# Earlier y splitting on the vector engine: staging buffers moved in the phase 1 layout, later store waits, new ring schedule and last merge order

A Trainium2 kernel in raw Bass, reviewed for correctness before it was run.

## The reference

~~~python
import math
import jax, jax.numpy as jnp
from jax import lax
import numpy as np
D_MODEL = 2048
BATCH = 1
SEQ = 512
DEPTH = 1
A_HEADS = 8
A_HEAD_DIM = 64
A_WIDTH = A_HEADS * 2 * A_HEAD_DIM
B_HEADS = 8
B_HEAD_DIM = 128
B_WIDTH = B_HEADS * B_HEAD_DIM
B_GROUPS = ((128, 1), (512, 4), (2048, 16))
C_WIDTH = 1024
C_CONV = 3
N_BRANCH = 3
Q_BLOCK = 128
N_ALIBI = A_HEADS + len(B_GROUPS) * B_HEADS
RMS_EPS = 1e-6
SPLIT_SIZES = ([A_WIDTH] * 4
               + [B_WIDTH] * (3 * len(B_GROUPS))
               + [B_WIDTH]
               + [C_WIDTH] * 4
               + [N_BRANCH * D_MODEL])
N_IN = int(sum(SPLIT_SIZES))
SPLIT_POINTS = [int(v) for v in np.cumsum(SPLIT_SIZES)[:-1]]
kernel_name = "hybrid_diffattn_dilated_shortconv_gated_merge"
def _rmsnorm(x, g):
    xf = x.astype(jnp.float32)
    y = xf * lax.rsqrt(jnp.mean(xf * xf, axis=-1, keepdims=True) + RMS_EPS)
    return (y * g.astype(jnp.float32)).astype(x.dtype)
def _alibi_slopes(n):
    return jnp.asarray(2.0 ** (-8.0 * np.arange(1, n + 1) / n), dtype=jnp.float32)
def _diff_attention(q, k, v, lam, slopes):
    bsz, seq = q.shape[:2]
    nb = seq // Q_BLOCK
    q = q.reshape(bsz, nb, Q_BLOCK, A_HEADS, 2, A_HEAD_DIM).transpose(1, 0, 2, 3, 4, 5)
    k = k.reshape(bsz, seq, A_HEADS, 2, A_HEAD_DIM)
    v = v.reshape(bsz, seq, A_HEADS, 2 * A_HEAD_DIM)
    kpos = jnp.arange(seq)
    scale = A_HEAD_DIM ** -0.5
    def one_block(args):
        qb, i = args
        s = jnp.einsum('bqhmd,bkhmd->bhmqk', qb, k, preferred_element_type=jnp.float32) * scale
        dist = (i * Q_BLOCK + jnp.arange(Q_BLOCK))[:, None] - kpos[None, :]
        s = s - slopes[:, None, None, None] * dist.astype(jnp.float32)
        s = jnp.where(dist >= 0, s, -jnp.inf)
        p = jax.nn.softmax(s, axis=-1)
        p = p[:, :, 0] - lam * p[:, :, 1]
        return jnp.einsum('bhqk,bkhe->bqhe', p.astype(v.dtype), v)
    o = lax.map(one_block, (q, jnp.arange(nb)))
    return o.transpose(1, 0, 2, 3, 4).reshape(bsz, seq, A_HEADS, 2 * A_HEAD_DIM)
def _dilated_group(q, k, v, dilation, n_offsets, slopes):
    bsz, seq, nh, hd = q.shape
    sub = seq // dilation
    nb = -(-sub // Q_BLOCK)
    subp = nb * Q_BLOCK
    def to_sub(t):
        t = t.reshape(bsz, sub, dilation, nh, hd).transpose(0, 2, 1, 3, 4)
        return jnp.pad(t, ((0, 0), (0, 0), (0, subp - sub), (0, 0), (0, 0)))
    def band(t):
        t = jnp.pad(to_sub(t), ((0, 0), (0, 0), (Q_BLOCK, 0), (0, 0), (0, 0)))
        t = t.reshape(bsz, dilation, nb + 1, Q_BLOCK, nh, hd)
        return jnp.concatenate([t[:, :, :-1], t[:, :, 1:]], axis=3)
    qs = to_sub(q).reshape(bsz, dilation, nb, Q_BLOCK, nh, hd)
    kb, vb = band(k), band(v)
    s = jnp.einsum('brnqhd,brnkhd->brnhqk', qs, kb,
                   preferred_element_type=jnp.float32) * (hd ** -0.5)
    qi = jnp.arange(Q_BLOCK)[:, None]
    ki = jnp.arange(2 * Q_BLOCK)[None, :]
    off = Q_BLOCK + qi - ki
    key_idx = (jnp.arange(nb)[:, None, None] - 1) * Q_BLOCK + ki
    valid = (off >= 0) & (off <= n_offsets) & (key_idx >= 0)
    s = s - slopes[:, None, None] * (off * dilation).astype(jnp.float32)
    s = jnp.where(valid[:, None], s, -jnp.inf)
    lse = jax.nn.logsumexp(s, axis=-1, keepdims=True)
    p = jnp.exp(s - lse)
    o = jnp.einsum('brnhqk,brnkhd->brnqhd', p.astype(v.dtype), vb)
    o = o.reshape(bsz, dilation, subp, nh, hd)[:, :, :sub]
    o = o.transpose(0, 2, 1, 3, 4).reshape(bsz, seq, nh, hd)
    lse = lse[..., 0].transpose(0, 1, 2, 4, 3).reshape(bsz, dilation, subp, nh)[:, :, :sub]
    lse = lse.transpose(0, 2, 1, 3).reshape(bsz, seq, nh)
    return o, lse
def setup_inputs(seed: int = 0) -> dict:
    key = jax.random.key(seed)
    ks = jax.random.split(key, 16)
    f32 = jnp.float32
    nrm = lambda k, shape, s: (jax.random.normal(k, shape, f32) * s).astype(f32)
    return {
        "x": nrm(ks[0], (BATCH, SEQ, D_MODEL), 1.0),
        "norm_g": 1.0 + nrm(ks[1], (DEPTH, D_MODEL), 0.02),
        "w_in": nrm(ks[2], (DEPTH, D_MODEL, N_IN), D_MODEL ** -0.5),
        "gate_b": nrm(ks[3], (DEPTH, N_BRANCH * D_MODEL), 0.02),
        "lambda_q1": nrm(ks[4], (DEPTH, A_HEAD_DIM), 0.1),
        "lambda_k1": nrm(ks[5], (DEPTH, A_HEAD_DIM), 0.1),
        "lambda_q2": nrm(ks[6], (DEPTH, A_HEAD_DIM), 0.1),
        "lambda_k2": nrm(ks[7], (DEPTH, A_HEAD_DIM), 0.1),
        "subln_g": 1.0 + nrm(ks[8], (DEPTH, 2 * A_HEAD_DIM), 0.02),
        "conv_w": nrm(ks[9], (DEPTH, C_CONV, C_WIDTH), C_CONV ** -0.5),
        "w_branch_a": nrm(ks[10], (DEPTH, A_WIDTH, D_MODEL), A_WIDTH ** -0.5),
        "w_branch_b": nrm(ks[11], (DEPTH, B_WIDTH, D_MODEL), B_WIDTH ** -0.5),
        "w_branch_c": nrm(ks[12], (DEPTH, C_WIDTH, D_MODEL), C_WIDTH ** -0.5),
        "w_out": nrm(ks[13], (DEPTH, D_MODEL, D_MODEL), D_MODEL ** -0.5),
        "final_g": 1.0 + nrm(ks[14], (D_MODEL,), 0.02),
    }
def reference(x, norm_g, w_in, gate_b, lambda_q1, lambda_k1, lambda_q2, lambda_k2,
              subln_g, conv_w, w_branch_a, w_branch_b, w_branch_c, w_out, final_g):
    bsz, seq, _ = x.shape
    slopes = _alibi_slopes(N_ALIBI)
    slopes_a = slopes[:A_HEADS]
    n_g = len(B_GROUPS)
    for l in range(DEPTH):
        h = _rmsnorm(x, norm_g[l])
        proj = jnp.einsum('bsd,df->bsf', h, w_in[l])
        parts = jnp.split(proj, SPLIT_POINTS, axis=-1)
        aq, ak, av, az = parts[0:4]
        b_qkv = parts[4:4 + 3 * n_g]
        bz = parts[4 + 3 * n_g]
        cb, cc, cx, cz = parts[5 + 3 * n_g:9 + 3 * n_g]
        gates = jax.nn.sigmoid(parts[9 + 3 * n_g] + gate_b[l]).reshape(bsz, seq, N_BRANCH, D_MODEL)
        lam_init = 0.8 - 0.6 * math.exp(-0.3 * l)
        lam = (jnp.exp(jnp.sum(lambda_q1[l] * lambda_k1[l]).astype(jnp.float32))
               - jnp.exp(jnp.sum(lambda_q2[l] * lambda_k2[l]).astype(jnp.float32)) + lam_init)
        oa = _diff_attention(aq, ak, av, lam, slopes_a)
        oa = (_rmsnorm(oa, subln_g[l]) * (1.0 - lam_init)).reshape(bsz, seq, A_WIDTH)
        ya = oa * jax.nn.silu(az)
        outs, lses = [], []
        for g, (window, dil) in enumerate(B_GROUPS):
            q, k, v = [t.reshape(bsz, seq, B_HEADS, B_HEAD_DIM) for t in b_qkv[3 * g:3 * g + 3]]
            o, lse = _dilated_group(q, k, v, dil, window // dil,
                                    slopes[A_HEADS + g * B_HEADS:A_HEADS + (g + 1) * B_HEADS])
            outs.append(o)
            lses.append(lse)
        wgt = jax.nn.softmax(jnp.stack(lses, axis=0), axis=0)
        ob = jnp.sum(wgt[..., None].astype(x.dtype) * jnp.stack(outs, axis=0), axis=0)
        yb = ob.reshape(bsz, seq, B_WIDTH) * jax.nn.silu(bz)
        u = jnp.pad(cc * cx, ((0, 0), (C_CONV - 1, 0), (0, 0)))
        conv = sum(conv_w[l][j] * u[:, j:j + seq] for j in range(C_CONV))
        yc = cb * conv * jax.nn.silu(cz)
        merged = (gates[:, :, 0] * jnp.einsum('bsw,wd->bsd', ya, w_branch_a[l])
                  + gates[:, :, 1] * jnp.einsum('bsw,wd->bsd', yb, w_branch_b[l])
                  + gates[:, :, 2] * jnp.einsum('bsw,wd->bsd', yc, w_branch_c[l]))
        x = x + jnp.einsum('bsd,de->bse', merged, w_out[l])
    return _rmsnorm(x, final_g)
_drawn_inputs = setup_inputs
def setup_inputs(seed=0):
    import zlib
    import numpy as np
    out = dict(_drawn_inputs(seed))
    spreads = {}
    factors = {'norm_g': 3.526,
     'gate_b': 8.0,
     'lambda_q1': 2.884,
     'lambda_k1': 7.938,
     'lambda_q2': 8.0,
     'lambda_k2': 3.275,
     'subln_g': 8.0,
     'final_g': 2.784}
    for name, (base, spread) in spreads.items():
        noise = np.random.default_rng([zlib.crc32(name.encode()), seed]).standard_normal(out[name].shape)
        drawn = base * np.exp(spread * noise) if base else spread * noise
        out[name] = __import__('jax').numpy.asarray(drawn.astype(out[name].dtype))
    for name, factor in factors.items():
        out[name] = (out[name] * factor).astype(out[name].dtype)
    return out
~~~

## The kernel before

This version passed the check below.

Parts that the change does not touch are left out, as marked.

~~~python
import math
from contextlib import ExitStack
import concourse.bass as bass
from concourse import mybir
P = 128
D = 2048
T = 512
KT = D // P
HEADS = 8
HU = 8 * P
RING = 3
NBLK1, NBLK2, NBLK3 = 18, 6, 16
NHU1, NHU2 = 36, 9
W1 = HEADS * NHU1
W2 = KT * NHU2
W3 = 2 * NBLK3
LAM_INIT = 0.8 - 0.6 * math.exp(-0.3 * 0)
EPS = 1e-6
FAR = 1e30
SCALE_A = 64 ** -0.5
SCALE_B = 128 ** -0.5
C_MA, C_M0, C_M12, C_ID, C_ONE, C_SL = 0, 512, 512 + 515, 1283, 1283 + 128, 1283 + 256
C_END = C_SL + 4 * HEADS
S_G, S_GB, S_SUB, S_CONV, S_FG = 0, 16, 64, 65, 89
S_END = 105
Y_ITEMS = [2, 2, 2, 1, 2, 1, 1, 1, 0]
M_ITEMS = [0, 0, 0, 0, 2, 2, 2, 2, 0]
N_Y, N_M = 12, 8
AQ, AK, AV, AZ, Q0, K0, Q1, K1, Q2, K2, V0, V1, V2, BZ, CB, CC, CX, CZ = range(NBLK1)
def first_merged_ring():
    ticks, y = [], 0
    for t in range(NHU2):
        items = [("y", y + m) for m in range(Y_ITEMS[t])]
        y += Y_ITEMS[t]
        ticks.append(items + [("w", W1 + RING + t)])
    return ticks
def last_merged_ring():
    ticks, m = [], 0
    for t in range(NHU2):
        ticks.append([("w", W1 + (KT - 1) * NHU2 + RING + t)] + [("m", m + x) for x in range(M_ITEMS[t])])
        m += M_ITEMS[t]
    return ticks
R_FIRST = W1 + RING
R_LAST = W1 + N_Y + (KT - 1) * NHU2 + RING
PLACE = {x: R_FIRST + n for n, x in enumerate(x for tick in first_merged_ring() for x in tick)}
PLACE |= {x: R_LAST + n for n, x in enumerate(x for tick in last_merged_ring() for x in tick)}
R_OUT = R_LAST + NHU2 + N_M
SPLIT = [AQ, AK, Q0, K0]
STAGED = SPLIT + [AV, V0, V1, V2]
TURN_P, TURN_V = [5, 8, 11, 14], [7, 10, 13]
TURN_SPLIT = [0, 1, 2, 3, 4, 5, 7, 8, 11, 14]
SPLIT_AT = (0, 8, 10)
FIRST_UNITS = [(0, 0), (1, 0), (0, 1), (1, 1)]
X_LOADS = [(0, 1), (1, 1)] + [(k, 2) for k in range(2, KT, 2)]
SQ_VECTOR, SQ_SCALAR = [9, 10], list(range(11, KT))
SQ_POOL = [k for k in range(KT) if k not in SQ_VECTOR + SQ_SCALAR]
X_ADDS = len(SQ_VECTOR + SQ_SCALAR)
BY_POOL = [3, 7, 11, 15]
BY_VECTOR = [k for k in range(KT) if k not in BY_POOL]
def program(nc, wst, x_t, cols_d, lam_d, const_d, out_d):
    f32, f32r = mybir.dt.float32, mybir.dt.float32r
    ALU, ACT, AX = mybir.AluOpType, mybir.ActivationFunctionType, mybir.AxisListType
    y_dram = nc.dram_tensor("y_dram", (3 * HEADS, P, T), f32, kind="Internal").ap()
    m_dram = nc.dram_tensor("m_dram", (KT, P, T), f32, kind="Internal").ap()
    with ExitStack() as ctx:
        def sb_in(c):
            return lambda name, shape, dt=f32: c.enter_context(nc.sbuf_tensor(name, shape, dt))
        def sem(name):
            return ctx.enter_context(nc.semaphore(name))
        sb = sb_in(ctx)
        act_hi, act_lo = sb("act_hi", [P, KT, T], f32r), sb("act_lo", [P, KT, T], f32r)
        raw = [sb(f"raw{i}", [P, HU]) for i in range(RING)]
        w_hi = [sb(f"w_hi{i}", [P, HU], f32r) for i in range(RING)]
        w_lo = [sb(f"w_lo{i}", [P, HU], f32r) for i in range(RING)]
        rstd = sb("rstd", [P, T])
        cols = sb("cols", [P, S_END])
        eps = sb("eps", [P, 1])
        lam_col = sb("lam_col", [P, 1])
        gsub = sb("gsub", [P, 1])
        ones = sb("ones", [P, P])
        ident = sb("ident", [P, P])
        with ExitStack() as c1:
            s1 = sb_in(c1)
            masks = s1("masks", [P, C_ID])
            slopes = s1("slopes", [P, 4 * HEADS])
            slope = s1("slope", [P, 4])
            taps = s1("taps", [P, 3])
            lam_in = s1("lam_in", [1, 4 * 64])
            lam_w = s1("lam_w", [1, 2 * 64])
            lam_s = s1("lam_s", [1, 8])
            nmax, sums, rsum = s1("nmax", [P, 2]), s1("sums", [P, 2]), s1("rsum", [P, 2])
            small_words = C_ID + 4 * HEADS + 7 + 6 * 64 + 8 + 6 + 64
            stage = [s1(f"stage{n}", [P, T]) for n in range(2)]
            z = s1("z", [P, T])
            cb, cc, cx = s1("cb", [P, T]), s1("cc", [P, T]), s1("cx", [P, T])
            blk = {b: stage[b % 2] for b in STAGED} | {AZ: z, BZ: z, CZ: z, CB: cb, CC: cc, CX: cx}
            for b in (Q1, K1, Q2, K2):
                blk[b] = s1(f"qk{b}", [P, T])
            qk_hi = {b: s1(f"qk_hi{b}", [P, T], f32r) for b in SPLIT}
            qk_lo = {b: s1(f"qk_lo{b}", [P, T], f32r) for b in SPLIT}
            v_hi, v_lo = s1("v_hi", [P, 4, P], f32r), s1("v_lo", [P, 4, P], f32r)
            v_g = {g: s1(f"v_g{g}", [P, 4, P]) for g in (1, 2)}
            pt_hi, pt_lo = s1("pt_hi", [P, 16 * P], f32r), s1("pt_lo", [P, 16 * P], f32r)
            pt_g = s1("pt_g", [P, 2, 4, P])
            sq_hi, sq_lo = s1("sq_hi", [P, T], f32r), s1("sq_lo", [P, T], f32r)
            ones_r = s1("ones_r", [P, P], f32r)
            th, tmp_a, o_a = s1("th", [P, T]), s1("tmp_a", [P, T]), s1("o_a", [P, T])
            sq_a, inv_a = th, tmp_a
            sc, pr = s1("sc", [P, 2 * T]), s1("pr", [P, 6 * P])
            y_a, y_b = s1("y_a", [P, T]), s1("y_b", [P, T])
            y_c = y_b
            u = s1("u", [P, T + 2])
            sc_a = sc[:, :].rearrange("p (m q) -> p m q", m=2)
            pt_a = [t[:, :].rearrange("p (n q) -> p n q", n=4) for t in (pt_hi, pt_lo)]
            pt_b = [t[:, :].rearrange("p (n c b) -> p n c b", n=4, c=4) for t in (pt_hi, pt_lo)]
        with ExitStack() as c0:
            s0 = sb_in(c0)
            s0("below", [P, small_words])
            x_raw = s0("x_raw", [P, KT, T])
            xacc, xacc_pool = s0("xacc", [P, T]), s0("xacc_pool", [P, T])
        with ExitStack() as c2:
            s2 = sb_in(c2)
            gate = [s2(f"gate{b}", [P, T]) for b in range(3)]
            merged = s2("merged", [P, T])
            y_hi, y_lo = s2("y_hi", [P, 3 * HEADS, T], f32r), s2("y_lo", [P, 3 * HEADS, T], f32r)
        with ExitStack() as c3:
            s3 = sb_in(c3)
            s3("kept", [P, 4 * T])
            res = s3("res", [P, KT, T])
            rsq = [s3(f"rsq{i}", [P, T]) for i in range(RING)]
            racc = s3("racc", [P, T])
            frstd = s3("frstd", [P, T])
            fcol = s3("fcol", [P, 4])
        pb = [ctx.enter_context(nc.psum_tensor(f"proj{i}", [P, T], f32)) for i in range(RING)]
        sc_ps = [ctx.enter_context(nc.psum_tensor(f"sc_ps{i}", [P, T], f32)) for i in range(2)]
        tr_ps = [ctx.enter_context(nc.psum_tensor(f"tr_ps{i}", [P, T], f32)) for i in range(2)]
        o_ps = ctx.enter_context(nc.psum_tensor("o_ps", [P, T], f32))
        cols_in, lam_ones_in, const_in = sem("cols_in"), sem("lam_ones_in"), sem("const_in")
        x_in = [sem(f"x_in{i}") for i in range(len(X_LOADS))]
        res_in = sem("res_in")
        raw_in = [sem(f"raw_in{i}") for i in range(RING)]
        y_stored = [sem(f"y_stored{b}") for b in range(3)]
        m_stored = sem("m_stored")
        out_stored = sem("out_stored")
        hi_done, lo_done, pe_used = sem("hi_done"), sem("lo_done"), sem("pe_used")
        evac_done = sem("evac_done")
        xh_done, xl_done = sem("xh_done"), sem("xl_done")
        xsq_done, xacc_add, ss_done, std_done = sem("xsq_done"), sem("xacc_add"), sem("ss_done"), sem("std_done")
        pool_sq, pool_add = sem("pool_sq"), sem("pool_add")
        sq_split = sem("sq_split")
        qh_done, ql_done, t_hi = sem("qh_done"), sem("ql_done"), sem("t_hi")
        m15_hi, m15_lo = sem("m15_hi"), sem("m15_lo")
        lam_sum, lam_exp, lam_set, lam_bc = sem("lam_sum"), sem("lam_exp"), sem("lam_set"), sem("lam_bc")
        s_ready, s_free = sem("s_ready"), sem("s_free")
        t_ready, t_free = sem("t_ready"), sem("t_free")
        o_ready, o_free = sem("o_ready"), sem("o_free")
        biased, exp_done, p_ready = sem("biased"), sem("exp_done"), sem("p_ready")
        th_ready, sq_ready, sd_ready, y_ready = sem("th_ready"), sem("sq_ready"), sem("sd_ready"), sem("y_ready")
        gate_done, m_ready = sem("gate_done"), sem("m_ready")
        rsq_done, racc_done, rg_done = sem("rsq_done"), sem("racc_done"), sem("rg_done")
        fcol_done, frstd_ps, frstd_done, fin_ready = sem("fcol_done"), sem("frstd_ps"), sem("frstd_done"), sem("fin_ready")
        fin_pool = sem("fin_pool")
        dve_step = sem("dve_step")
        block = ctx.enter_context(nc.Block())
        def natural(ap):
            return ap
        def by_class(ap):
            return ap.rearrange("p (b c) -> p c b", c=4)
        def as_class(ap):
            return ap.rearrange("p (c b) -> p c b", c=4)
        @block.sync
        def _(sp):
            def load_w(slot, n):
                src = wst[n, :, :] if isinstance(n, int) else wst[bass.ds(n, 1), :, :].rearrange("o p f -> p (o f)")
                sp.dma_start(raw[slot][:, :], src).then_inc(raw_in[slot], 16)
            def load_pair(slot, dram, item):
                sp.dma_start(raw[slot][:, :].rearrange("p (t q) -> p t q", t=2),
                             dram[2 * item:2 * item + 2, :, :].rearrange("t p q -> p t q")).then_inc(raw_in[slot], 16)
            sp.dma_start(cols[:, :], cols_d).then_inc(cols_in, 16)
            for g, (k, n) in enumerate(X_LOADS):
                if k in SPLIT_AT:
                    load_w(SPLIT_AT.index(k), SPLIT_AT.index(k))
                sp.dma_start(x_raw[:, k:k + n, :], x_t[k:k + n, :, :].rearrange("k p t -> p k t")).then_inc(x_in[g], 16)
            sp.dma_start(masks[:, :], const_d[:, 0:C_ID]).then_inc(const_in, 16)
            sp.dma_start(ident[:, :], const_d[:, C_ID:C_ID + P]).then_inc(const_in, 16)
            sp.dma_start(slopes[:, :], const_d[:, C_SL:C_END]).then_inc(const_in, 16)
            with sp.Fori(1, W1 // RING + 1) as i:
                for s in range(RING):
                    sp.wait_ge(lo_done, RING * i + s - RING + 1)
                    load_w(s, RING * i + s)
            for b in range(2):
                sp.wait_ge(y_stored[b], 16 * (HEADS + 1))
            r = W1 + RING
            for kind, n in [x for tick in first_merged_ring() for x in tick]:
                sp.wait_ge(lo_done, r - RING + 1)
                if kind == "y":
                    if n == N_Y - 1:
                        sp.wait_ge(y_stored[2], 16 * (HEADS + 1))
                    load_pair(r % RING, y_dram, n)
                else:
                    load_w(r % RING, n)
                r += 1
            n0 = W1 + NHU2 + RING
            with sp.Fori(0, (KT - 2) * NHU2 // RING) as i:
                for s in range(RING):
                    sp.wait_ge(lo_done, RING * i + (r + s - RING + 1))
                    load_w((r + s) % RING, RING * i + (n0 + s))
            r += (KT - 2) * NHU2
            for kind, n in [x for tick in last_merged_ring() for x in tick]:
                sp.wait_ge(lo_done, r - RING + 1)
                if kind == "m" and n < N_M - 1:
                    sp.wait_ge(m_stored, 16 * (2 * n + 3))
                    load_pair(r % RING, m_dram, n)
                elif kind == "m":
                    sp.wait_ge(m_stored, 16 * KT)
                    sp.dma_start(raw[r % RING][:, 0:T], m_dram[KT - 2, :, :]).then_inc(raw_in[r % RING], 16)
                else:
                    load_w(r % RING, n)
                r += 1
            n0 = W1 + W2 + RING
            left = W3 - RING
            with sp.Fori(0, left // RING) as i:
                for s in range(RING):
                    sp.wait_ge(lo_done, RING * i + (r + s - RING + 1))
                    load_w((r + s) % RING, RING * i + (n0 + s))
            for s in range(left - left % RING, left):
                sp.wait_ge(lo_done, r + s - RING + 1)
                load_w((r + s) % RING, n0 + s)
            for n, k in enumerate(BY_POOL):
                sp.wait_ge(fin_pool, n + 1)
                sp.dma_start(out_d[k, :, :], res[:, k, :]).then_inc(out_stored, 16)
            sp.wait_ge(out_stored, 16 * KT)
        @block.gpsimd
        def _(pool):
            for n, k in enumerate(SQ_POOL):
                pool.wait_ge(xl_done, k + 1)
                dst = xacc_pool[:, :] if n == 0 else x_raw[:, k, :]
                nc.gpsimd.tensor_tensor(dst, x_raw[:, k, :], x_raw[:, k, :], ALU.mult).then_inc(pool_sq, 1)
                if n:
                    pool.wait_ge(pool_sq, n + 1)
                    if n > 1:
                        pool.wait_ge(pool_add, n - 1)
                    nc.gpsimd.tensor_tensor(xacc_pool[:, :], xacc_pool[:, :], x_raw[:, k, :], ALU.add).then_inc(pool_add, 1)
            pool.wait_ge(rsq_done, 1)
            nc.gpsimd.tensor_copy(racc[:, :], rsq[0][:, :]).then_inc(racc_done, 1)
            def add_squares(m, s):
                pool.wait_ge(rsq_done, 3 * m + (2 + s))
                pool.wait_ge(racc_done, 3 * m + (1 + s))
                nc.gpsimd.tensor_tensor(racc[:, :], racc[:, :], rsq[(1 + s) % RING][:, :], ALU.add).then_inc(racc_done, 1)
            with pool.Fori(0, 4) as m:
                for s in range(3):
# ... lines 252 to 258 left out
        def _(pe):
# ... lines 260 to 381 left out
            blocks(0, 2)
            with pe.Fori(1, HEADS) as i:
                blocks(i, 0)
            def merge_block(evac, ready, y_needed=(0, 0, 0)):
# ... lines 386 to 390 left out
                for b in range(3):
# ... lines 392 to 395 left out
                    multiply(b, (6 + b) % RING, y_hi, y_lo, 8 * b, True, True)
            evac0 = NBLK1 * HEADS
            merge_block(evac0, [W1 + t + 1 if t < RING else PLACE["w", W1 + t] + 1 for t in range(NHU2)],
                        [PLACE["y", 4 * b + 3] + 1 for b in range(3)])
            with pe.Fori(1, KT - 1) as j:
                merge_block(NBLK2 * j + evac0, [NHU2 * j + (W1 + N_Y + t + 1) for t in range(NHU2)])
            n_last = W1 + (KT - 1) * NHU2
            merge_block(NBLK2 * (KT - 1) + evac0,
                        [n_last + N_Y + t + 1 if t < RING else PLACE["w", n_last + t] + 1 for t in range(NHU2)])
            evac0 += NBLK2 * KT
            n0 = W1 + W2
# ... lines 407 to 436 left out
        def _(act):
# ... lines 438 to 440 left out
            for b in range(3):
                act.sem_inc(y_stored[b], 16)
            act.sem_inc(m_stored, 16)
            def split_hi(slot_raw, slot_w, used, loads):
# ... lines 445 to 489 left out
            def store_y(i, b, tile):
                act.dma_start(y_dram[bass.ds(i + HEADS * b, 1), :, :].rearrange("o p q -> p (o q)"), tile[:, :]).then_inc(y_stored[b], 16)
            def head(i):
                fresh = isinstance(i, int)
                for w in range(NBLK1):
# ... lines 495 to 528 left out
                    if w == 9:
                        act.wait_ge(y_ready, 2 * i + 1)
                        store_y(i, 0, y_a)
                    if w == 15:
                        act.wait_ge(o_free, 2 * i + 3)
                        store_y(i, 1, y_b)
                    if w == CZ:
                        act.wait_ge(y_ready, 2 * i + 2)
                        store_y(i, 2, y_c)
            head(0)
            with act.Fori(1, HEADS) as i:
                head(i)
            def tanh_gate(done, b, col):
                act.wait_ge(evac_done, done)
                nc.scalar.activation(gate[b][:, :], gate[b][:, :], ACT.Tanh, scale=0.5, bias=col).then_inc(gate_done, 1)
            evac0 = NBLK1 * HEADS + RING
            r = W1 + RING
            for t, tick in enumerate(first_merged_ring()):
# ... lines 547 to 590 left out
            def square_out(evac, k, s, rounds):
# ... lines 592 to 601 left out
                nc.scalar.activation(x_k, x_k, ACT.Copy, scale=g_k).then_inc(rg_done, 1)
            evac1 = NBLK1 * HEADS + NBLK2 * KT + RING
            for t in range(2):
                a, b = r + t, n + t
# ... lines 606 to 627 left out
        def _(dve):
# ... lines 629 to 714 left out
                end.then_inc(s_free, 1)
                dve.wait_ge(s_free, 9 * i + (q + 2))
                link(nc.vector.reduce_max(rsum[:, :], sc_a[:, :, 0:n], AX.X))
                ts(nmax[:, :], rsum[:, :], -SCALE_A, None, ALU.mult).then_inc(biased, 1)
            def norm_a(i, q):
                n = P * (q + 1)
                dve.wait_ge(exp_done, 8 * i + (q + 1))
                link(nc.vector.reciprocal(rsum[:, :], sums[:, :]))
                link(tt(rsum[:, 1:2], rsum[:, 1:2], lam_col[:, :], ALU.mult))
                link(ts(tmp_a[:, 0:n], sc_a[:, 1, 0:n], rsum[:, 1:2], None, ALU.mult))
                stt(pr[:, 0:n], sc_a[:, 0, 0:n], rsum[:, 0:1], tmp_a[:, 0:n], ALU.mult, ALU.subtract).then_inc(p_ready, 1)
            def bias_b(i, c):
                dve.wait_ge(s_ready, 9 * i + (6 + c))
                if c:
                    dve.wait_ge(p_ready, 8 * i + (4 + c))
                m0 = C_M0 + 3 - c
                stt(sc[:, 0:T], masks[:, m0:m0 + T], slope[:, 1:2], sc_ps[0][:, :], ALU.mult, ALU.add)
                for g in (1, 2):
                    end = stt(sc[:, (3 + g) * P:(4 + g) * P], masks[:, C_M12 + (g - 1) * P:C_M12 + g * P],
                              slope[:, 1 + g:2 + g], sc_ps[1][:, (g - 1) * P:g * P], ALU.mult, ALU.add)
                end.then_inc(s_free, 1)
                dve.wait_ge(s_free, 9 * i + (7 + c))
                link(nc.vector.reduce_max(rsum[:, 0:1], sc[:, 0:6 * P], AX.X))
                ts(nmax[:, 0:1], rsum[:, 0:1], -SCALE_B, None, ALU.mult).then_inc(biased, 1)
            def norm_b(i, c):
                dve.wait_ge(exp_done, 8 * i + (5 + c))
                link(nc.vector.reciprocal(rsum[:, 0:1], sums[:, 0:1]))
                ts(pr[:, :], sc[:, 0:6 * P], rsum[:, 0:1], None, ALU.mult).then_inc(p_ready, 1)
            def turned(i, idx, hi_part, dst, n):
                dve.wait_ge(t_hi, len(TURN_SPLIT) * i + (TURN_SPLIT.index(idx) + 1))
                tt(dst, tr_ps[idx % 2][:, 0:n * P].rearrange("p (n q) -> p n q", n=n), hi_part.bitcast(f32),
                   ALU.subtract).then_inc(t_free, 1)
            def turned_whole(i, idx, dst, n):
                dve.wait_ge(t_ready, 16 * i + (idx + 1))
                nc.vector.tensor_copy(dst, tr_ps[idx % 2][:, 0:n * P].rearrange("p (n q) -> p n q", n=n)).then_inc(t_free, 1)
            def split_block(i, w):
                dve.wait_ge(qh_done, len(SPLIT) * i + (SPLIT.index(w) + 1))
                tt(qk_lo[w][:, :], blk[w][:, :], qk_hi[w][:, :].bitcast(f32), ALU.subtract).then_inc(ql_done, 1)
            def silu(i, idx, w):
                dve.wait_ge(th_ready, 3 * i + (idx + 1))
                link(stt(blk[w][:, :], th[:, :], 1.0, blk[w][:, :], ALU.add, ALU.mult))
            def head(i):
                fresh = isinstance(i, int)
                link(nc.vector.tensor_copy(slope[:, :], slopes[:, bass.ds(4 * i, 4)]))
                link(nc.vector.tensor_copy(taps[:, :], cols[:, bass.ds(3 * i + S_CONV, 3)]))
                for w in range(NBLK1):
                    if 3 <= w < 7:
                        norm_a(i, w - 3)
                    if 11 <= w < 15:
                        norm_b(i, w - 11)
                    if not (fresh and w < 2):
                        split_1(i, 2 * w)
                    if fresh and w == 0:
                        split_1(i, 1)
                        split_1(i, 2)
                        reciprocal_root()
                    if w == 4:
                        silu(i, 0, AZ)
                    if w == 12:
                        turned(i, TURN_V[0], v_hi[:, :, :], v_lo[:, :, :], 4)
                    if w in (13, 14):
                        turned_whole(i, TURN_V[w - 12], v_g[w - 12][:, :, :], 4)
                    if w == 14:
                        silu(i, 1, BZ)
                    if w == 9:
                        dve.wait_ge(sd_ready, i + 1)
                        link(nc.vector.reciprocal(inv_a[:, :], inv_a[:, :]))
                        link(stt(o_a[:, :], o_a[:, :], gsub[:, :], inv_a[:, :], ALU.mult, ALU.mult))
                        dve.wait_ge(y_stored[0], 16 * i + 16)
                        stt(y_a[:, :], o_a[:, :], 0.5, blk[AZ][:, :], ALU.mult, ALU.mult).then_inc(y_ready, 1)
                    scale_block(i, w)
                    if not (fresh and w == 0):
                        split_1(i, 2 * w + 1)
                    if w in SPLIT:
                        split_block(i, w)
                    if 2 <= w < 6:
                        bias_a(i, w - 2)
                    if 10 <= w < 14:
                        bias_b(i, w - 10)
                    if w == 3:
                        turned(i, 0, v_hi[:, :, :], v_lo[:, :, :], 4)
                    if 3 <= w < 7:
                        q = w - 3
                        turned(i, 1 + q, *[t[:, 0:q + 1, q * P:(q + 1) * P] for t in pt_a], q + 1)
                    if 11 <= w < 15:
                        c = w - 11
                        turned(i, TURN_P[c], *[t[:, :, c, :] for t in pt_b], 4)
                        turned_whole(i, TURN_P[c] + 1, pt_g[:, :, c, :], 2)
                    if w == 7:
                        dve.wait_ge(o_ready, 2 * i + 1)
                        nc.vector.tensor_copy(o_a[:, :], o_ps[:, :]).then_inc(o_free, 1)
                        dve.wait_ge(sq_ready, i + 1)
                        tt(sq_lo[:, :], sq_a[:, :], sq_hi[:, :].bitcast(f32), ALU.subtract).then_inc(sq_split, 1)
                    if w == 8:
                        dve.wait_ge(s_ready, 9 * i + 5)
                        ts(sq_a[:, :], sc_ps[0][:, :], 1.0 / P, EPS, ALU.mult, ALU.add).then_inc(s_free, 1)
                    if w == 15:
                        dve.wait_ge(o_ready, 2 * i + 2)
                        dve.wait_ge(y_stored[1], 16 * i + 16)
                        dve.wait_ge(y_stored[2], 16 * i + 16)
                        stt(y_b[:, :].rearrange("p (b c) -> p b c", c=4), o_ps[:, :].rearrange("p (c b) -> p b c", c=4), 0.5,
                            blk[BZ][:, :].rearrange("p (b c) -> p b c", c=4), ALU.mult, ALU.mult).then_inc(o_free, 1)
                    if w == CX:
                        dve.wait_ge(evac_done, NBLK1 * i + (RING + CX + 1))
                        link(tt(u[:, 2:T + 2], blk[CC][:, :], blk[CX][:, :], ALU.mult))
                        link(ts(blk[CC][:, :], u[:, 2:T + 2], taps[:, 2:3], None, ALU.mult))
                        link(stt(blk[CC][:, :], u[:, 1:T + 1], taps[:, 1:2], blk[CC][:, :], ALU.mult, ALU.add))
                        link(stt(blk[CC][:, :], u[:, 0:T], taps[:, 0:1], blk[CC][:, :], ALU.mult, ALU.add))
                        link(tt(blk[CC][:, :], blk[CC][:, :], blk[CB][:, :], ALU.mult))
                    if w == CZ:
                        silu(i, 2, CZ)
                        dve.wait_ge(y_stored[2], 16 * i + 16)
                        dve.wait_ge(y_stored[1], 16 * i + 32)
                        stt(y_c[:, :], blk[CC][:, :], 0.5, blk[CZ][:, :], ALU.mult, ALU.mult).then_inc(y_ready, 1)
            dve.wait_ge(const_in, 16 * 3)
            before = steps["n"]
            head(0)
            links = steps["n"] - before - 1
            with dve.Fori(1, HEADS) as i:
                enter(i - 1, links)
                head(i)
                leave(HEADS - 1)
            def merge(j, t, used, gates):
                if t in (1, 3, 5):
                    b = t // 2
                    dve.wait_ge(pe_used, used)
                    tt(gate[b][:, :], pb[b][:, :], rstd[:, :], ALU.mult).then_inc(evac_done, 1)
                if t >= 6:
                    b = t - 6
                    dve.wait_ge(pe_used, used)
                    dve.wait_ge(gate_done, gates)
                    stt(gate[b][:, :], gate[b][:, :], 1.0, pb[b][:, :], ALU.add, ALU.mult).then_inc(evac_done, 1)
                    if b == 1:
                        dve.wait_ge(evac_done, NBLK2 * j + (NBLK1 * HEADS + RING + 5))
                        link(tt(gate[0][:, :], gate[0][:, :], gate[1][:, :], ALU.add))
                    if b == 2:
                        dve.wait_ge(evac_done, NBLK2 * j + (NBLK1 * HEADS + RING + 6))
                        dve.wait_ge(m_stored, 16 * j + 16)
                        tt(merged[:, :], gate[0][:, :], gate[2][:, :], ALU.add).then_inc(m_ready, 1)
            n_last = W1 + (KT - 1) * NHU2
            for b in range(3):
                dve.wait_ge(y_stored[b], 16 * (HEADS + 1))
            r = W1 + RING
            for t, tick in enumerate(first_merged_ring()):
                for kind, n in tick:
                    if kind == "y":
                        split_lo_pair(r % RING, y_lo, y_hi, n, r + 1)
                    else:
                        split_lo(r % RING, n % RING, r + 1)
                    r += 1
                merge(0, t, W1 + RING + t + 1, 3)
            with dve.Fori(1, KT - 1) as j:
                enter(j - 1, 1)
                for t in range(NHU2):
                    split_lo(t % RING, t % RING, NHU2 * j + (W1 + N_Y + RING + t + 1))
                    merge(j, t, NHU2 * j + (W1 + RING + t + 1), 3 * j + 3)
                leave(KT - 2)
            r = R_LAST
            for t, tick in enumerate(last_merged_ring()):
                for kind, n in tick:
                    if kind == "w":
                        split_lo(r % RING, n % RING, r + 1)
                    elif n < N_M - 1:
                        split_lo_pair(r % RING, act_lo, act_hi, n, r + 1)
                    else:
                        dve.wait_ge(hi_done, r + 1)
                        tt(act_lo[:, KT - 2, :], raw[r % RING][:, 0:T], act_hi[:, KT - 2, :].bitcast(f32),
                           ALU.subtract).then_inc(lo_done, 1)
                    r += 1
                merge(KT - 1, t, n_last + RING + t + 1, 3 * KT)
            dve.wait_ge(m15_hi, 1)
            tt(act_lo[:, KT - 1, :], merged[:, :], act_hi[:, KT - 1, :].bitcast(f32), ALU.subtract).then_inc(m15_lo, 1)
            r, n = R_OUT, W1 + W2 + RING
            def add_residual(used, bank, blk_i):
                dve.wait_ge(pe_used, used)
                x_i = res[:, blk_i, :] if isinstance(blk_i, int) else res[:, bass.ds(blk_i, 1), :].rearrange("p o q -> p (o q)")
                stt(x_i, pb[bank][:, :], 0.5, x_i, ALU.mult, ALU.add).then_inc(evac_done, 1)
            for t in range(2):
                split_lo((r + t) % RING, (n + t) % RING, r + t + 1)
            dve.wait_ge(res_in, 16)
            add_residual(n + 2, 0, 0)
            def out_round(m, splits):
                for s in range(3):
                    for half in range(2):
                        t = 2 * s + half
                        if t < splits:
                            split_lo((r + 2 + t) % RING, (n + 2 + t) % RING, 6 * m + (r + 2 + t + 1))
                    add_residual(6 * m + (n + 2 + 2 * s + 2), (1 + s) % RING, 3 * m + (1 + s))
            with dve.Fori(0, 4) as m:
                out_round(m, 6)
            out_round(4, 3)
            dve.wait_ge(std_done, 2)
            nc.vector.reciprocal(fcol[:, :], fcol[:, :]).then_inc(fcol_done, 1)
            dve.wait_ge(frstd_done, 1)
            for k in BY_VECTOR:
                tt(res[:, k, :], res[:, k, :], frstd[:, :], ALU.mult).then_inc(fin_ready, 1)
def kernel(**inputs):
    import numpy as np
    import concourse.bacc as bacc
    from concourse.bass_utils import run_bass_kernel_spmd
    def get(name):
        return np.ascontiguousarray(inputs[name])
    const = np.zeros((P, C_END), np.float32)
    p = np.arange(P)[:, None]
    dist = p + (T - P) - np.arange(T)[None, :]
    const[:, C_MA:C_MA + T] = np.where(dist >= 0, dist, FAR)
    dist = 4 * p + 3 - np.arange(515)[None, :]
    const[:, C_M0:C_M0 + 515] = np.where((dist >= 0) & (dist <= 128), dist, FAR)
    dist = 4 * (p - np.arange(P)[None, :])
    const[:, C_M12:C_M12 + P] = np.where(dist >= 0, dist, FAR)
    const[:, C_M12 + P:C_M12 + 2 * P] = np.where((dist >= 0) & (dist % 16 == 0), dist, FAR)
    const[:, C_ID:C_ID + P] = np.eye(P)
    const[:, C_ONE:C_ONE + P] = 1.0
    slopes = 2.0 ** (-8.0 * np.arange(1, 4 * HEADS + 1) / (4 * HEADS))
    for h in range(HEADS):
        const[:, C_SL + 4 * h] = -slopes[h] / SCALE_A
        for g in range(3):
            const[:, C_SL + 4 * h + 1 + g] = -slopes[HEADS + g * HEADS + h] / SCALE_B
    def units(w, half):
        return w[half * 8 * P:(half + 1) * 8 * P].reshape(8, P, -1, P).transpose(2, 1, 0, 3).reshape(-1, P, HU)
    w_in = get("w_in")[0]
    wi = [units(w_in, half) for half in range(2)]
    wb = [units(get(f"w_branch_{x}")[0], 0) for x in "abc"]
    wo = [units(get("w_out")[0], half) for half in range(2)]
    nb = HEADS
    order = [0, nb, 2 * nb, 3 * nb]
    b0 = 4 * nb
    order += [b0, b0 + nb, b0 + 3 * nb, b0 + 4 * nb, b0 + 6 * nb, b0 + 7 * nb]
    order += [b0 + 2 * nb, b0 + 5 * nb, b0 + 8 * nb, b0 + 9 * nb]
    c0 = b0 + 10 * nb
    order += [c0, c0 + nb, c0 + 2 * nb, c0 + 3 * nb]
    g0 = c0 + 4 * nb
    wst = np.empty((W1 + W2 + W3, P, HU), np.float32)
    n = 0
    for h in range(HEADS):
        for b in order:
            for half in range(2):
                wst[n] = wi[half][b + h]
                n += 1
    for n_first, (w, half) in enumerate(FIRST_UNITS):
        wst[n_first] = wi[half][order[w]]
    for j in range(KT):
        for b in range(3):
            for half in range(2):
                wst[n] = wi[half][g0 + b * KT + j]
                n += 1
        for b in range(3):
            wst[n] = wb[b][j]
            n += 1
    for j in range(NBLK3):
        for half in range(2):
            wst[n] = wo[half][j]
            n += 1
    x_t = np.ascontiguousarray(get("x")[0].T).reshape(KT, P, T)
    cols = np.concatenate([
        get("norm_g")[0].reshape(KT, P).T,
        get("gate_b")[0].reshape(3, KT, P).transpose(2, 1, 0).reshape(P, 48),
        get("subln_g")[0].reshape(P, 1),
        get("conv_w")[0].reshape(3, HEADS, P).transpose(2, 1, 0).reshape(P, 24),
        get("final_g").reshape(KT, P).T], axis=1)
    lam = np.stack([get(f"lambda_{x}")[0] for x in ("q1", "k1", "q2", "k2")]).reshape(1, 256)
    arrays = {"wst": wst, "x_t": x_t, "cols_d": np.ascontiguousarray(cols), "lam_d": lam, "const_d": const}
    nc = bacc.Bacc("TRN2", target_bir_lowering=False, num_devices=1)
    args = [nc.dram_tensor(k, a.shape, mybir.dt.from_np(a.dtype), kind="ExternalInput").ap() for k, a in arrays.items()]
    args.append(nc.dram_tensor("out_0", (KT, P, T), mybir.dt.float32, kind="ExternalOutput").ap())
    program(nc, *args)
    r = run_bass_kernel_spmd(nc, [arrays], core_ids=[0])
    return r.results[0]["out_0"].reshape(D, T).T.reshape(1, T, D)
~~~

## The change

The change shortens the hand-over from the head loop to the merge phase and the tail of the last merge block. The staging tiles `y_a` and `y_b` move to the front of the phase 1 layout, away from the memory that later becomes `y_lo`, so the vector engine can split the first y pairs before the last y store has landed. It waits for the stores only before the first gate evacuation. `Y_ITEMS` brings the y pairs in earlier, and in the last block the three branch merges run ahead of that tick's splits.

~~~diff
--- before.py
+++ after.py
@@ -22,9 +22,9 @@
 C_MA, C_M0, C_M12, C_ID, C_ONE, C_SL = 0, 512, 512 + 515, 1283, 1283 + 128, 1283 + 256
 C_END = C_SL + 4 * HEADS
 S_G, S_GB, S_SUB, S_CONV, S_FG = 0, 16, 64, 65, 89
 S_END = 105
-Y_ITEMS = [2, 2, 2, 1, 2, 1, 1, 1, 0]
+Y_ITEMS = [2, 2, 2, 2, 2, 1, 1, 0, 0]
 M_ITEMS = [0, 0, 0, 0, 2, 2, 2, 2, 0]
 N_Y, N_M = 12, 8
 AQ, AK, AV, AZ, Q0, K0, Q1, K1, Q2, K2, V0, V1, V2, BZ, CB, CC, CX, CZ = range(NBLK1)
 def first_merged_ring():
@@ -89,8 +89,10 @@
             lam_w = s1("lam_w", [1, 2 * 64])
             lam_s = s1("lam_s", [1, 8])
             nmax, sums, rsum = s1("nmax", [P, 2]), s1("sums", [P, 2]), s1("rsum", [P, 2])
             small_words = C_ID + 4 * HEADS + 7 + 6 * 64 + 8 + 6 + 64
+            y_b, y_a = s1("y_b", [P, T]), s1("y_a", [P, T])
+            y_c = y_b
             stage = [s1(f"stage{n}", [P, T]) for n in range(2)]
             z = s1("z", [P, T])
             cb, cc, cx = s1("cb", [P, T]), s1("cc", [P, T]), s1("cx", [P, T])
             blk = {b: stage[b % 2] for b in STAGED} | {AZ: z, BZ: z, CZ: z, CB: cb, CC: cc, CX: cx}
@@ -106,10 +108,8 @@
             ones_r = s1("ones_r", [P, P], f32r)
             th, tmp_a, o_a = s1("th", [P, T]), s1("tmp_a", [P, T]), s1("o_a", [P, T])
             sq_a, inv_a = th, tmp_a
             sc, pr = s1("sc", [P, 2 * T]), s1("pr", [P, 6 * P])
-            y_a, y_b = s1("y_a", [P, T]), s1("y_b", [P, T])
-            y_c = y_b
             u = s1("u", [P, T + 2])
             sc_a = sc[:, :].rearrange("p (m q) -> p m q", m=2)
             pt_a = [t[:, :].rearrange("p (n q) -> p n q", n=4) for t in (pt_hi, pt_lo)]
             pt_b = [t[:, :].rearrange("p (n c b) -> p n c b", n=4, c=4) for t in (pt_hi, pt_lo)]
@@ -851,18 +851,19 @@
                         dve.wait_ge(evac_done, NBLK2 * j + (NBLK1 * HEADS + RING + 6))
                         dve.wait_ge(m_stored, 16 * j + 16)
                         tt(merged[:, :], gate[0][:, :], gate[2][:, :], ALU.add).then_inc(m_ready, 1)
             n_last = W1 + (KT - 1) * NHU2
-            for b in range(3):
-                dve.wait_ge(y_stored[b], 16 * (HEADS + 1))
             r = W1 + RING
             for t, tick in enumerate(first_merged_ring()):
                 for kind, n in tick:
                     if kind == "y":
                         split_lo_pair(r % RING, y_lo, y_hi, n, r + 1)
                     else:
                         split_lo(r % RING, n % RING, r + 1)
                     r += 1
+                if t == 1:
+                    for b in range(3):
+                        dve.wait_ge(y_stored[b], 16 * (HEADS + 1))
                 merge(0, t, W1 + RING + t + 1, 3)
             with dve.Fori(1, KT - 1) as j:
                 enter(j - 1, 1)
                 for t in range(NHU2):
@@ -870,8 +871,10 @@
                     merge(j, t, NHU2 * j + (W1 + RING + t + 1), 3 * j + 3)
                 leave(KT - 2)
             r = R_LAST
             for t, tick in enumerate(last_merged_ring()):
+                if t >= 6:
+                    merge(KT - 1, t, n_last + RING + t + 1, 3 * KT)
                 for kind, n in tick:
                     if kind == "w":
                         split_lo(r % RING, n % RING, r + 1)
                     elif n < N_M - 1:
@@ -880,9 +883,10 @@
                         dve.wait_ge(hi_done, r + 1)
                         tt(act_lo[:, KT - 2, :], raw[r % RING][:, 0:T], act_hi[:, KT - 2, :].bitcast(f32),
                            ALU.subtract).then_inc(lo_done, 1)
                     r += 1
-                merge(KT - 1, t, n_last + RING + t + 1, 3 * KT)
+                if t < 6:
+                    merge(KT - 1, t, n_last + RING + t + 1, 3 * KT)
             dve.wait_ge(m15_hi, 1)
             tt(act_lo[:, KT - 1, :], merged[:, :], act_hi[:, KT - 1, :].bitcast(f32), ALU.subtract).then_inc(m15_lo, 1)
             r, n = R_OUT, W1 + W2 + RING
             def add_residual(used, bank, blk_i):
~~~

## The check

The check is the build for the chip, then a run in the instruction-level simulator with its race detector on. The run must end, and the outputs must be finite and agree with the reference within bounds. The ways it can end:

A. it passes
B. a data race: two accesses to the same memory (SBUF, PSUM or DRAM) that nothing orders, a PSUM bank conflict among them
C. a semaphore race: a wait that different increments can meet, or an increment or clear that is not ordered with a wait and can change what the wait sees
D. deadlock or hang: instructions wait on each other for ever, whether the build finds the cycle, the simulator stops, or the run times out
E. NaN or inf turns up in an output or on the way
F. wrong values: finite, but they differ from the reference by more than the check allows
G. a read of memory that was never written or still holds another tile's data, or an access out of bounds
H. the build refuses the kernel: no space, an operand or instruction that the hardware rules do not allow, or a check of the builder such as low-precision accumulation
I. the chip stops the program with an error

## The review, before the run

**Ring counts.** The new `Y_ITEMS` sums to 12 = `N_Y`. Every engine shown builds its order from `first_merged_ring()` and `PLACE`. Items 3, 7 and 11 land in ticks 1, 3 and 6. The PE needs them at units 6, 7 and 8, so no wait points forward. Safe.

**Last ring.** `merge(KT - 1, t, ...)` for t ≥ 6 needs PE unit `n_last + t`, whose weight is placed in tick t-3. Safe.
- It also needs `gate_done` 3*KT. With DVE stopped before tick 6, SP can still load three positions, exactly tick 6's `w, m4, m5`.
- ACT can therefore finish tick 6. Only a third tanh placed after tick 7's loads would deadlock, which is unlikely. Link counts are unchanged.

**DRAM order.** y items 8 to 10 hold y_c of heads 0 to 5. DVE's head 7 wait `y_stored[2], 16 * i + 16` covers them through `lo_done`. Item 11 has its own SP wait. Safe.

**Phase 0 overlay.** `y_b` and `y_a` now lie over `x_raw`, and `xacc` lies under `qk_lo`. All of these are first written after `rstd`, when the squares have been consumed. `u` keeps its offset, and the other shifted tiles only move up. Total space is unchanged.

**Early `y_lo` writes.** Before its wait, DVE writes `y_lo` 0..7, words 14336 to 18432 of the overlay. That memory held `pt_hi`, `pt_lo` and `pt_g`. Their PE reads end before `o_ready` 2*i+2, which DVE awaited at w == 15. Safe.

**The moved buffers against phase 2.** Phase 2 places three gates and `merged` in words 0 to 2047, and `y_hi` from word 2048. The small tiles sum to 1720 words, about 1752 with padding; `small_words` bounds them at 1784.
- `y_b` therefore covers about 1752 to 2264, and `y_a` about 2264 to 2776.
- `y_b` lies under the end of `merged` and also under roughly the first 216 words of `y_hi[:, 0, :]`. Even unpadded it ends at 2232, past 2048.
- `y_a` lies under `y_hi` 0 and 1. That is safe: SP awaits `y_stored[0]` before it loads pair 0, and ACT needs that load.
- `y_b` is also `y_c`, the last tile stored. In head 7, ACT does `act.wait_ge(y_ready, 2 * i + 2)`, issues `store_y(i, 2, y_c)` and goes on to the first merged ring.
- Tick 0 starts with y pair 0, whose high part ACT writes to `y_hi[:, 0:2, :]`. SP's load of that pair waits only for `y_stored[0]`, `y_stored[1]` and `lo_done` 289. DVE signals the latter at w == 16, before y_c exists, so the raw data may already be present.
- Nothing shown makes ACT wait for `y_stored[2]` before this write. SP waits for it only at item 11. DVE waits at the end of tick 1, after ACT's pair 0. Issuing the DMA from ACT does not mean its read has completed.

Before the change `y_b` lay near words 23128 to 23640, under `y_lo` 17 and 18. Only DVE writes there, and it waited for all three stores first. ACT needed no wait, and none stands before its loop. The new position exposes the y_c store's SBUF read to ACT's write. Only an unseen wait inside ACT's omitted loop body would close this, and such a wait would largely cancel the benefit of the DVE deferral.

**DVE writes to gate and merged.** The wait before `merge(0, 1, ...)` covers `gate[0]`, and later `merged` over `y_b`. Safe.

**Numerics and dtypes.** The arithmetic is unchanged.

**Least trusted place:** `y_b` lying under `y_hi[:, 0, :]` while its last store is in flight.

A 0.23, B 0.65, C 0.01, D 0.05, E 0.01, F 0.03, G 0.01, H 0.01, I 0.00

Forecast: B

## The result

The version read memory that it had not written, or went out of bounds.

~~~text
RuntimeError: Attempt to read data for sbuf tensor y_b (id: 34) accessed memory that's potentially conflicting with
  - y_hi (line 67, 
~~~

## The repair

A later version passed the same check. Against the failing version:

~~~diff
--- before.py
+++ after.py
@@ -75,29 +75,29 @@
         rstd = sb("rstd", [P, T])
         cols = sb("cols", [P, S_END])
         eps = sb("eps", [P, 1])
         lam_col = sb("lam_col", [P, 1])
         gsub = sb("gsub", [P, 1])
         ones = sb("ones", [P, P])
         ident = sb("ident", [P, P])
         with ExitStack() as c1:
             s1 = sb_in(c1)
+            y_b, y_a = s1("y_b", [P, T]), s1("y_a", [P, T])
+            y_c = y_b
             masks = s1("masks", [P, C_ID])
             slopes = s1("slopes", [P, 4 * HEADS])
             slope = s1("slope", [P, 4])
             taps = s1("taps", [P, 3])
             lam_in = s1("lam_in", [1, 4 * 64])
             lam_w = s1("lam_w", [1, 2 * 64])
             lam_s = s1("lam_s", [1, 8])
             nmax, sums, rsum = s1("nmax", [P, 2]), s1("sums", [P, 2]), s1("rsum", [P, 2])
-            small_words = C_ID + 4 * HEADS + 7 + 6 * 64 + 8 + 6 + 64
-            y_b, y_a = s1("y_b", [P, T]), s1("y_a", [P, T])
-            y_c = y_b
+            small_words = 2 * T + C_ID + 4 * HEADS + 7 + 6 * 64 + 8 + 6 + 64
             stage = [s1(f"stage{n}", [P, T]) for n in range(2)]
             z = s1("z", [P, T])
             cb, cc, cx = s1("cb", [P, T]), s1("cc", [P, T]), s1("cx", [P, T])
             blk = {b: stage[b % 2] for b in STAGED} | {AZ: z, BZ: z, CZ: z, CB: cb, CC: cc, CX: cx}
             for b in (Q1, K1, Q2, K2):
                 blk[b] = s1(f"qk{b}", [P, T])
             qk_hi = {b: s1(f"qk_hi{b}", [P, T], f32r) for b in SPLIT}
             qk_lo = {b: s1(f"qk_lo{b}", [P, T], f32r) for b in SPLIT}
             v_hi, v_lo = s1("v_hi", [P, 4, P], f32r), s1("v_lo", [P, 4, P], f32r)
~~~

## Which parts matter

Each of these was run through the same check:

- only the part of the repair at lines 84 to 84 (from `masks = s1("masks", [P, C_ID])`) of the failing version: was refused by the build ("ValueError: Tensor name 'y_b' already used (TensorDebugInfo(tensor_name='y_b', format='NC', shape=VecI64([128, 512]))) /   line 986, in kernel: program(nc, *args) /   line 95, in program: y_b, y_a = s1("y_b", [P, T]), s1("y_a", [P, T])")

## Why

The fault is an overlap in the phase 1 and phase 2 layouts that no wait shown protects. The change places `y_b, y_a = s1("y_b", [P, T]), s1("y_a", [P, T])` directly after the small tiles. Unpadded, those take 1283 + 32 + 4 + 3 + 256 + 128 + 8 + 6 = 1720 words per partition, so `y_b` covers words 1720 to 2231. Padding can only push it higher, to about 1784 by the slack in `small_words`.

Phase 2 reuses the same memory. Three gates and `merged` take 4 × 512 = 2048 words, so `y_hi[:, 0, :]` starts at word 2048. At least the last 184 words of `y_b` lie under it.

`y_b` is also `y_c`, and in the code shown only ACT's stores read it. At `w == CZ` of the last head ACT runs `act.wait_ge(y_ready, 2 * i + 2)` and `store_y(i, 2, y_c)`, then moves on to the first merged ring. That ring starts with y pair 0, whose high part goes to `y_hi[:, 0:2, :]`.

Before loading pair 0, SP waits for `y_stored[0]`, `y_stored[1]` and `lo_done`. It waits for `y_stored[2]` only at `n == N_Y - 1`. DVE waits for the last store's count only after the splits of tick 1. Neither orders the last store's read before the write into `y_hi`.

When that read took place, part of `y_b` had become `y_hi` data. The tool's message points to this: "Attempt to read data for sbuf tensor y_b" meets memory "potentially conflicting with" `y_hi`. The earlier store from `y_b`, of branch 1, is not the suspect, because SP awaits it before pair 0.

In the version before the change `y_b` lay near word 23128, under `y_lo`. DVE writes `y_lo`, and it waited for all three stores first.

The repair allocates `y_b` and `y_a` first in phase 1, at words 0 to 1023, under `gate[0]` and `gate[1]`. DVE first writes `gate[0]` in `merge(0, 1, ...)`, after its deferred waits for all three `y_stored` counts. ACT's tanh on a gate waits for `evac_done`. The overlap with `y_hi` is gone and the new overlap is ordered, so this is a cure rather than a silenced check.

Deleting the old allocation is part of the move. The one part run, the new allocation alone, was refused with "Tensor name 'y_b' already used", so it says nothing about the race. `small_words = 2 * T + ...` keeps `x_raw` above the small tiles. Without it, `x_raw` would start at word 1784 while `masks`, loaded by an early DMA, would reach about word 2307 (not run).

`Y_ITEMS`, the deferred DVE waits and the order of the last merge are the same in the repaired version as in the failing one. None of them fails the check in the repaired layout, and the deferred waits are what now protect `y_b`.

The evidence leaves some things open. The message is cut off, and "line 67" is by count the shared allocation helper, so it does not name the instruction. ACT's loop body is left out, so the writer of `y_hi` is inferred. Whether moving `y_b` alone would do was not run.

## On a chip

By the code it could do harm. The last y_c store could pick up `y_hi` values in its final columns, and head 7's branch c would then be wrong without an error. The Trainium skill, page "DMA: Bandwidth & Descriptors", says that only the full count of a DMA's completion semaphore means that all its data has landed; how often the timing would go wrong on a chip was not run.

## The review in hindsight

The review named the cause but chose another letter. It put 0.65 on a data race and 0.01 on G.

The deciding step was to compute both layouts: "Even unpadded it ends at 2232, past 2048". It then asked who awaits the last store: "Nothing shown makes ACT wait for `y_stored[2]` before this write." It also traced why the old place was harmless, since only DVE writes `y_lo`. The tool named the same two tensors.

The flaw lies in the step from cause to symptom. An unordered read and write was taken to be reported as a race, without asking what the simulator does when the write comes first. The bytes of `y_b` are then held by a tensor of another name, and the late read is refused on those grounds. The review's own event order pointed there: the store is issued, the raw pair may already be present, and ACT writes `y_hi` while the DMA read is pending.

## What to carry to other kernels

When a buffer is moved within overlaid layouts, recompute its word range against every tensor of the next phase, and list which engine writes each overlapped tensor. A wait on one engine protects only what that engine writes, or what is ordered behind it; here DVE's wait covered the gates but not `y_hi`. Issuing a store is not its completion, so a source tile must be treated as in use until an engine instruction that overwrites it is ordered behind the store's completion. An unprotected overlay of this kind may be reported as a read of another tensor's data rather than as a race.
